# Interleaving the seven-product groups of the fast multiplication, with a third weight-form buffer, half-piece weight loads and a new chunk sequence

A Trainium2 kernel in Tile, reviewed for correctness before it was run.

## The reference

~~~python
import math
import jax, jax.numpy as jnp
from jax import lax
import numpy as np
D_MODEL = 1024
BATCH = 1
SEQ = 256
DEPTH = 1
HEAD_DIM = 128
MOBA_HEADS = 6
MOBA_BLOCK = 256
MOBA_TOPK = 3
MOBA_QCHUNK = 32
GMLP_GROUPS = 6
GMLP_GROUP_DIM = 128
GMLP_CHUNK = 128
XATTN_HEADS = 4
MEM_LEN = 256
ROPE_THETA = 500000.0
ROT_DIM = HEAD_DIM // 4
EPS = 1e-6
A_WIDTH = MOBA_HEADS * HEAD_DIM
B_WIDTH = GMLP_GROUPS * GMLP_GROUP_DIM
C_WIDTH = XATTN_HEADS * HEAD_DIM
IN_SPLITS = (A_WIDTH, A_WIDTH, A_WIDTH, A_WIDTH, B_WIDTH, B_WIDTH, B_WIDTH, C_WIDTH, C_WIDTH, D_MODEL, D_MODEL, D_MODEL)
IN_WIDTH = 4 * A_WIDTH + 3 * B_WIDTH + 2 * C_WIDTH + 3 * D_MODEL
kernel_name = "hybrid_moba_gmlp_xattn_gated_layer"
def rms_norm(x, g):
    xf = x.astype(jnp.float32)
    y = xf * lax.rsqrt(jnp.mean(xf * xf, axis=-1, keepdims=True) + EPS)
    return (y * g.astype(jnp.float32)).astype(x.dtype)
def layer_norm(x, g):
    xf = x.astype(jnp.float32)
    mu = jnp.mean(xf, axis=-1, keepdims=True)
    var = jnp.mean(jnp.square(xf - mu), axis=-1, keepdims=True)
    return ((xf - mu) * lax.rsqrt(var + EPS) * g.astype(jnp.float32)).astype(x.dtype)
def split_cols(t, widths):
    offs, acc = [], 0
    for w in widths[:-1]:
        acc += w
        offs.append(acc)
    return jnp.split(t, offs, axis=-1)
def partial_rope(x, pos):
    half = ROT_DIM // 2
    inv_freq = ROPE_THETA ** (-jnp.arange(0, ROT_DIM, 2, dtype=jnp.float32) / ROT_DIM)
    ang = pos.astype(jnp.float32)[:, None] * inv_freq[None, :]
    cos = jnp.cos(ang)[None, :, None, :].astype(x.dtype)
    sin = jnp.sin(ang)[None, :, None, :].astype(x.dtype)
    x1, x2, rest = x[..., :half], x[..., half:ROT_DIM], x[..., ROT_DIM:]
    return jnp.concatenate([x1 * cos - x2 * sin, x2 * cos + x1 * sin, rest], axis=-1)
def moba_attention(q, k, v):
    B, S, H, dh = q.shape
    n_blocks = -(-S // MOBA_BLOCK)
    k_sel_n = min(MOBA_TOPK, n_blocks)
    pad = n_blocks * MOBA_BLOCK - S
    scale = HEAD_DIM ** -0.5
    qh = jnp.transpose(q, (0, 2, 1, 3))
    kh = jnp.pad(jnp.transpose(k, (0, 2, 1, 3)), ((0, 0), (0, 0), (0, pad), (0, 0)))
    vh = jnp.pad(jnp.transpose(v, (0, 2, 1, 3)), ((0, 0), (0, 0), (0, pad), (0, 0)))
    k_blk = kh.reshape(B, H, n_blocks, MOBA_BLOCK, dh)
    v_blk = vh.reshape(B, H, n_blocks, MOBA_BLOCK, dh)
    k_mean = jnp.mean(k_blk.astype(jnp.float32), axis=3)
    b_ix = jnp.arange(B)[:, None, None, None]
    h_ix = jnp.arange(H)[None, :, None, None]
    blk_ids = jnp.arange(n_blocks)
    def chunk_fn(c):
        start = c * MOBA_QCHUNK
        qc = lax.dynamic_slice_in_dim(qh, start, MOBA_QCHUNK, axis=2)
        pos_q = start + jnp.arange(MOBA_QCHUNK)
        own = start // MOBA_BLOCK
        bs = jnp.einsum('bhqd,bhnd->bhqn', qc.astype(jnp.float32), k_mean)
        bs = jnp.where((blk_ids < own)[None, None, None, :], bs, -jnp.inf)
        _, sel_idx = lax.top_k(bs, k_sel_n)
        sel_valid = sel_idx < own
        k_sel = k_blk[b_ix, h_ix, sel_idx]
        v_sel = v_blk[b_ix, h_ix, sel_idx]
        lg_sel = jnp.einsum('bhqd,bhqkpd->bhqkp', qc, k_sel).astype(jnp.float32) * scale
        lg_sel = jnp.where(sel_valid[..., None], lg_sel, -jnp.inf)
        lg_sel = lg_sel.reshape(B, H, MOBA_QCHUNK, k_sel_n * MOBA_BLOCK)
        k_own = lax.dynamic_index_in_dim(k_blk, own, axis=2, keepdims=False)
        v_own = lax.dynamic_index_in_dim(v_blk, own, axis=2, keepdims=False)
        key_pos = own * MOBA_BLOCK + jnp.arange(MOBA_BLOCK)
        causal = key_pos[None, :] <= pos_q[:, None]
        lg_own = jnp.einsum('bhqd,bhpd->bhqp', qc, k_own).astype(jnp.float32) * scale
        lg_own = jnp.where(causal[None, None], lg_own, -jnp.inf)
        p = jax.nn.softmax(jnp.concatenate([lg_sel, lg_own], axis=-1), axis=-1).astype(v.dtype)
        p_sel = p[..., :k_sel_n * MOBA_BLOCK].reshape(B, H, MOBA_QCHUNK, k_sel_n, MOBA_BLOCK)
        p_own = p[..., k_sel_n * MOBA_BLOCK:]
        return (jnp.einsum('bhqkp,bhqkpd->bhqd', p_sel, v_sel)
                + jnp.einsum('bhqp,bhpd->bhqd', p_own, v_own))
    out = lax.map(chunk_fn, jnp.arange(S // MOBA_QCHUNK))
    return jnp.transpose(out, (1, 0, 3, 2, 4)).reshape(B, S, H * dh)
def gmlp_spatial_gate(u, v, ln_g, w_spatial, b_spatial):
    B, S, _ = v.shape
    vn = layer_norm(v, ln_g).reshape(B, S // GMLP_CHUNK, GMLP_CHUNK, GMLP_GROUPS, GMLP_GROUP_DIM)
    w_causal = jnp.tril(w_spatial)
    mixed = jnp.einsum('gts,bnsgd->bntgd', w_causal, vn) + jnp.transpose(b_spatial)[None, None, :, :, None]
    return u * mixed.reshape(B, S, B_WIDTH)
def memory_cross_attention(q, mem_n, w_mem_kv):
    B, S, _ = q.shape
    M = mem_n.shape[1]
    mk, mv = jnp.split(mem_n @ w_mem_kv, 2, axis=-1)
    qh = q.reshape(B, S, XATTN_HEADS, HEAD_DIM)
    kh = mk.reshape(B, M, XATTN_HEADS, HEAD_DIM)
    vh = mv.reshape(B, M, XATTN_HEADS, HEAD_DIM)
    lg = jnp.einsum('bshd,bmhd->bhsm', qh, kh).astype(jnp.float32) * (HEAD_DIM ** -0.5)
    p = jax.nn.softmax(lg, axis=-1).astype(q.dtype)
    return jnp.einsum('bhsm,bmhd->bshd', p, vh).reshape(B, S, C_WIDTH)
def setup_inputs(seed: int = 0) -> dict:
    key = jax.random.key(seed)
    ks = jax.random.split(key, 16)
    f32 = jnp.float32
    def nrm(k, shape, fan_in):
        return jax.random.normal(k, shape, f32) * (fan_in ** -0.5)
    def gain(k, shape):
        return 1.0 + 0.1 * jax.random.normal(k, shape, f32)
    return {
        "x": jax.random.normal(ks[0], (BATCH, SEQ, D_MODEL), f32),
        "mem": jax.random.normal(ks[1], (BATCH, MEM_LEN, D_MODEL), f32),
        "norm_g": gain(ks[2], (DEPTH, D_MODEL)),
        "mem_norm_g": gain(ks[3], (DEPTH, D_MODEL)),
        "final_norm_g": gain(ks[4], (D_MODEL,)),
        "w_in": nrm(ks[5], (DEPTH, D_MODEL, IN_WIDTH), D_MODEL),
        "w_mem_kv": nrm(ks[6], (DEPTH, D_MODEL, 2 * C_WIDTH), D_MODEL),
        "gmlp_ln_g": gain(ks[7], (DEPTH, B_WIDTH)),
        "w_spatial": nrm(ks[8], (DEPTH, GMLP_GROUPS, GMLP_CHUNK, GMLP_CHUNK), GMLP_CHUNK),
        "b_spatial": gain(ks[9], (DEPTH, GMLP_GROUPS, GMLP_CHUNK)),
        "w_branch_a": nrm(ks[10], (DEPTH, A_WIDTH, D_MODEL), A_WIDTH),
        "w_branch_b": nrm(ks[11], (DEPTH, B_WIDTH, D_MODEL), B_WIDTH),
        "w_branch_c": nrm(ks[12], (DEPTH, C_WIDTH, D_MODEL), C_WIDTH),
        "w_out": nrm(ks[13], (DEPTH, D_MODEL, D_MODEL), D_MODEL),
    }
def reference(x, mem, norm_g, mem_norm_g, final_norm_g, w_in, w_mem_kv, gmlp_ln_g,
              w_spatial, b_spatial, w_branch_a, w_branch_b, w_branch_c, w_out):
    B, S, _ = x.shape
    pos = jnp.arange(S)
    for layer in range(DEPTH):
        h = rms_norm(x, norm_g[layer])
        (qa, ka, va, ga, ub, vb, gb, qc, gc, ma, mb, mc) = split_cols(h @ w_in[layer], IN_SPLITS)
        qa = partial_rope(qa.reshape(B, S, MOBA_HEADS, HEAD_DIM), pos)
        ka = partial_rope(ka.reshape(B, S, MOBA_HEADS, HEAD_DIM), pos)
        va = va.reshape(B, S, MOBA_HEADS, HEAD_DIM)
        out_a = moba_attention(qa, ka, va) * jax.nn.silu(ga)
        out_b = gmlp_spatial_gate(ub, vb, gmlp_ln_g[layer], w_spatial[layer], b_spatial[layer]) * jax.nn.silu(gb)
        mem_n = rms_norm(mem, mem_norm_g[layer])
        out_c = memory_cross_attention(qc, mem_n, w_mem_kv[layer]) * jax.nn.silu(gc)
        y = (jax.nn.sigmoid(ma) * (out_a @ w_branch_a[layer])
             + jax.nn.sigmoid(mb) * (out_b @ w_branch_b[layer])
             + jax.nn.sigmoid(mc) * (out_c @ w_branch_c[layer]))
        x = x + y @ w_out[layer]
    return rms_norm(x, final_norm_g)
_drawn_inputs = setup_inputs
def setup_inputs(seed=0):
    import zlib
    import numpy as np
    out = dict(_drawn_inputs(seed))
    spreads = {}
    factors = {'mem_norm_g': 8.0, 'gmlp_ln_g': 2.676, 'b_spatial': 4.25}
    for name, (base, spread) in spreads.items():
        noise = np.random.default_rng([zlib.crc32(name.encode()), seed]).standard_normal(out[name].shape)
        drawn = base * np.exp(spread * noise) if base else spread * noise
        out[name] = __import__('jax').numpy.asarray(drawn.astype(out[name].dtype))
    for name, factor in factors.items():
        out[name] = (out[name] * factor).astype(out[name].dtype)
    return out
~~~

## The kernel before

This version passed the check below.

Parts that the change does not touch are left out, as marked.

~~~python
from contextlib import ExitStack
import numpy as np
import concourse.bass as bass
import concourse.tile as tile
from concourse import mybir
from concourse._compat import with_exitstack
from concourse.masks import make_identity
F32 = mybir.dt.float32
F32R = mybir.dt.float32r
BF16 = mybir.dt.bfloat16
AF = mybir.ActivationFunctionType
OP = mybir.AluOpType
AX = mybir.AxisListType
PSUM = bass.MemoryType.PSUM
D = 1024
S = 256
KD = D // 128
HA, GB, HC = 6, 6, 4
AW, BW, CW = 768, 768, 512
EPS = 1e-6
SCALE = 128 ** -0.5
NEG = -3.0e38
CH = 1024
PIECE = 2 * CH
NG = 2 * KD
SPAN = {"fea": 2.78, "st": 1.365}
AHEAD = 1.2
ORDER = (1, 2, 5, 3, 6, 7, 4)
FAST = 6
SEQUENCE = ("q0 . k0 . q1 . k1 . . q2 . k2 . q3 . . k3 . q4 . k4 . . q5 . k5 . ga0 . ga1 . ga2 . . ga3 . ga4 . ga5 . . "
            "gc0 . gc1 . gc2 . . gc3 . w00 w01 . . w10 w11 . . w02 w12 . . w03 w04 . . w05 w13 . . w14 w15 . . . w06 w07 "
            ". w16 w17")
def plan():
    p = [("mvk", 0), ("qc", 0)]
    st = [("st", (g, i)) for g in range(FAST) for i in ORDER]
    for what in SEQUENCE.split():
        if what == ".":
            p.append(st.pop(0))
        elif what[0] == "w":
            p.append(("br", (int(what[1]), int(what[2]))))
        else:
            p.append((what[:-1], int(what[-1])))
    assert not st, len(st)
    return p
TOK = ("qc",)
HALVES = [("v", 0), ("k", 0), ("v", 1), ("k", 1), ("v", 2), ("k", 2), ("v", 3), ("k", 3), ("v", 4), ("k", 4), ("v", 5),
          ("k", 5), ("k", 6), ("k", 7), ("v", 6), ("v", 7)]
PLAN = plan()
PE, DVE, ACT, POOL, QUEUE = range(5)
class Units:
    def __init__(self, start, ahead, margin):
        self.t, self.ahead, self.margin = [start] * 5, ahead, margin
        self.todo, self.end, self.pe, self.room = [], {}, {}, 0.0
    def add(self, name, e, us, fn, after=(), first=False, wait=0.0, due=10 ** 6):
        self.todo.insert(0 if first else len(self.todo), (name, e, us, fn, tuple(after), wait, due))
    def chain(self, name, *parts, after=(), due=10 ** 6, first=False):
        for i, (e, us, fn) in enumerate(parts):
            n = name if i == len(parts) - 1 else f"{name}.{i}"
            self.add(n, e, us, fn, after, due=due[i] if isinstance(due, list) else due, first=first)
            after = [n]
    def run(self, e, us, ready=0.0):
        tail = {DVE: 0.085, ACT: 0.1}.get(e, 0.0)
        self.t[e] = max(self.t[e], ready) + us - tail
        if e == POOL:
            self.t[DVE] += 0.4 * us
        return self.t[e] + tail
    def ready(self, after):
        return max([self.end[a] for a in after], default=0.0) + 0.1
    def fits(self, u, i, pe, now):
        name, e, us, fn, after, wait, due = u
        due = due if pe else min([due] + [int(self.pe[a]) + 4 for a in after if a in self.pe])
        if pe != (e == PE) or any(a not in self.end for a in after):
            return False
        if i >= due or e is None:
            return True
        if pe:
            return self.ready(after) + self.margin <= now
        if e == QUEUE:
            return self.ready(after) <= now
        lead = 0.5 if e == POOL else max(0.3, self.room - (2.4 if e == ACT else 1.3) - self.ahead - us)
        return self.t[e] <= now + lead and self.ready(after) <= max(now, self.t[e]) + 0.3
    def slot(self, i, pe):
        now, u = self.t[PE], True
        while u:
# ... lines 85 to 87 left out
            if u:
                self.todo.remove(u)
                name, e, us, fn, after, wait, due = u
                up = [self.pe[a] for a in after if a in self.pe and self.pe[a] % 1 == 0]
                if e == PE:
                    self.pe[name] = i
                elif up and e == ACT:
                    self.pe[name] = up[0] + 0.5
                at = self.ready(after)
                self.end[name] = (at if e is None else self.run(e, us, at)) + wait
                fn()
@with_exitstack
def tile_hybrid_layer(ctx: ExitStack, tc: tile.TileContext, mw, xT, mem, x, fin_g, ln_g, w, ws, w_sp, b_spt, rope, out):
    nc = tc.nc
    ctx.enter_context(tc.manual_schedule())
    const = ctx.enter_context(tc.tile_pool(name="const", bufs=1))
    act = ctx.enter_context(tc.tile_pool(name="act", bufs=1))
    wts = ctx.enter_context(tc.tile_pool(name="wts", bufs=1))
    work = ctx.enter_context(tc.tile_pool(name="work", bufs=2))
    psum = ctx.enter_context(tc.tile_pool(name="psum", bufs=1, space=PSUM))
    V = {}
    def slot_tile(name, shape, tag, dt=F32):
        V[name] = act.tile(shape, dt, name=name, tag=tag)
        return V[name]
    def pair(name, tag, n):
        t = slot_tile(name, [128, n, 2, S], tag, F32R)
        V[name + "h"], V[name + "l"] = t[:, :, 0, :], t[:, :, 1, :]
        return V[name + "h"], V[name + "l"]
    def bank():
        return psum.tile([128, 512], F32, name="aux", tag="aux", bufs=4)
    def acc_bank():
        return psum.tile([128, 512], F32, name="acc", tag="acc", bufs=4)
    def tsl(t):
        return slice(t * 128, (t + 1) * 128)
    def hsl(h):
        return slice(h * 128, (h + 1) * 128)
    LOPAD = 64
    RAW, SPL, LEAD, JT = 3, 5, 4, 1
    raw, hi, lo = {}, {}, {}
    chunks = []
    for name, g in PLAN:
        if name == "mvk":
            chunks += [("mvk", HALVES[2 * i], HALVES[2 * i + 1]) for i in range(KD)]
        elif name in TOK:
            chunks += [("tok", name, g * 512, 2 * i) for i in range(4)]
        elif name == "st":
            chunks += [("st", *g, i) for i in range(2)]
        elif name == "br":
            chunks.append(("br", *g))
        else:
            chunks.append(("fea", name, g))
    n_br = len(chunks)
    at_br = {k[1:]: i for i, k in enumerate(chunks) if k[0] == "br"}
    for kh in range(2):
        for c in range(2):
            chunks += [("out", c, kh * 4), ("out", c, kh * 4 + 2)]
    PLAIN = [c for c, k in enumerate(chunks) if k[0] != "st"]
    place = {c: divmod(m, 2) for m, c in enumerate(PLAIN)}
    def raw_alloc(j):
        raw[j] = wts.tile([128, PIECE], F32, name="raw", tag="raw", bufs=RAW)
    def load_part(j, a, b):
        src = bass.AP(tensor=w.tensor, offset=w.offset + j * 128 * PIECE + a, ap=[[PIECE, 128], [1, b - a]])
        nc.sync.dma_start(raw[j][:, a:b], src)
    def load(j):
        raw_alloc(j)
        parts = 2 if 12 <= j < 21 else 1
        for i in range(parts):
            load_part(j, i * PIECE // parts, (i + 1) * PIECE // parts)
    def block(g, i, h):
        return bass.AP(tensor=ws.tensor, offset=ws.offset + (4 * g + i) * 128 * PIECE + h * CH, ap=[[PIECE, 128], [1, CH]])
    def form_tile(i):
        if f"form{i}" not in V:
            V[f"form{i}"] = (wts if i == 0 else act).tile([128, PIECE], F32, name=f"form{i}", tag=("f0", "mr")[i])
        return V[f"form{i}"]
    def form_half(i, h):
        return form_tile(i)[:, h * CH:(h + 1) * CH]
    def form_load(i, g, b, h):
        nc.sync.dma_start(form_half(i, h), block(g, b, h))
    def form_add(i, g, b, h):
        nc.gpsimd.dma_start(form_half(i, h), block(g, b, h), accum_op=OP.add)
    def form_sum(i, g, b, h):
        nc.vector.tensor_tensor(form_half(i, h), form_half(i, h), form_half(1 - i, h), OP.add)
        U.run(DVE, 1.23)
    FORMS = {1: (0, 0), 5: (0, 1), 6: (0, 3), 4: (0, 2), 2: (1, 2), 7: (1, 1), 3: (1, 3)}
    def buf(g, i):
        return FORMS[i][0] ^ (g % 2)
    HOW = {5: (form_add, 8.0), 7: (form_add, 8.0), 4: (form_add, 8.0), 6: (form_sum, 1.5)}
    def split_alloc(c):
        if "hi" not in V:
            for n, pad in (("hi", 0), ("lo", LOPAD)):
                if pad:
                    wts.tile([128, pad], F32, name=n + "pad", tag=n + "pad")
                V[n] = wts.tile([128, SPL, CH], F32R, name=n, tag=n)
        hi[c], lo[c] = V["hi"][:, c % SPL, :], V["lo"][:, c % SPL, :]
    def source(c):
        if c in place:
            q, h = place[c]
            return raw[q][:, h * CH:(h + 1) * CH]
        _, g, i, h = chunks[c]
        return form_half(buf(g, i), h)
    def split_hi(c, a=0, b=CH):
        nc.scalar.activation(hi[c][:, a:b], source(c)[:, a:b], AF.Copy)
    def split_lo(c, a=0, b=CH):
        nc.vector.tensor_tensor(lo[c][:, a:b], source(c)[:, a:b], hi[c][:, a:b].bitcast(F32),
                                OP.subtract)
    def split(c):
        split_alloc(c)
        split_hi(c)
        split_lo(c)
    def split2(src, dh, dl):
        nc.scalar.activation(dh, src, AF.Copy)
        nc.vector.tensor_tensor(dl, src, dh.bitcast(F32), OP.subtract)
    XW = S + 512
    st = [act.tile([128, NG + 4 * XW], F32, name="st0", tag="p1"), act.tile([128, 4 * XW], F32, name="st1", tag="p2")]
    gain = st[0][:, 0:NG]
    gains = const.tile([128, NG], F32, name="gains")
    def st_k(k, a, b):
        o = (NG if k < 4 else 0) + (k % 4) * XW
        return st[k // 4][:, o + a:o + b]
    def load_st(queue, k, a, b):
        o = 0 if k < 4 else -NG - 4 * XW
        row, at = (NG + XW, 0) if k == 0 else (XW, 128 * (NG + k * XW))
        a, b = (a and a + NG, b + NG) if k == 0 else (a, b)
        src = bass.AP(tensor=mw.tensor, offset=mw.offset + at + a, ap=[[row, 128], [1, b - a]])
        o += NG + k * XW if k else 0
        queue.dma_start(st[k // 4][:, o + a:o + b], src)
    def mem_k(k):
        return st_k(k, 0, S)
    def load_wk(queue, k):
        src = bass.AP(tensor=w.tensor, offset=w.offset + (2 + k // 4) * 128 * PIECE + (k % 4) * 512,
                      ap=[[PIECE, 128], [1, 512]])
        queue.dma_start(raw[2 + k // 4][:, (k % 4) * 512:(k % 4) * 512 + 512], src)
    def load_x(parts=1):
        slot_tile("xk", [128, 2, D], "xr")
        for i in range(parts):
            rows = slice(2 * i // parts, 2 * (i + 1) // parts)
            nc.sync.dma_start(V["xk"][:, rows, :], x[:, rows, :])
    def load_x_row(t):
        if t == 0:
            slot_tile("xk", [128, 2, D], "mr")
        nc.sync.dma_start(V["xk"][:, t, :], x[:, t, :])
    def load_xt(i):
        if i == 0:
            slot_tile("xt", [128, KD, S], "xr")
        nc.sync.dma_start(V["xt"][:, 4 * i:4 * i + 4, :], xT[:, 4 * i:4 * i + 4, :])
    raw_alloc(2)
    raw_alloc(3)
    load_st(nc.sync, 0, 0, S + 256)
    load_st(nc.scalar, 0, S + 256, XW)
# ... lines 237 to 242 left out
    load_xt(0)
    raw_alloc(4)
    load_part(4, 0, CH)
    load_xt(1)
    load_part(4, CH, PIECE)
    def load_mem():
        for t, g in enumerate(("och", "ocl")):
            slot_tile(f"mm{t}", [128, D], g)
            nc.sync.dma_start(V[f"mm{t}"], mem[:, t, :])
    ones = const.tile([128, 128], F32R, name="ones")
    eps = const.tile([128, 1], F32, name="eps")
    ident = const.tile([128, 128], F32, name="ident")
# ... lines 255 to 259 left out
    warm = nc.const_aps.tensor(1.0, (128, 512), BF16)
    wp = bank()
    for n in 8 * [512]:
        nc.tensor.matmul(wp[:, 0:n], warm[:, 0:128], warm[:, 0:n], start=True, stop=True)
    mh, ml = pair("m", "x2", KD)
    rstd = const.tile([128, 2], F32, name="rstd")
    rstm = const.tile([128, 2], F32, name="rstm")
    ssx = const.tile([128, 2], F32, name="ssx")
    ssm = const.tile([128, 2], F32, name="ssm")
    bc = {}
    def row_squares(src, acc):
        nc.scalar.activation(src, src, AF.Square, accum_out=acc)
    rts = const.tile([128, 4], F32, name="rts")
    def rms_rows(acc, dst, rt):
        return (ACT, 0.35, lambda: nc.scalar.activation(rt, acc, AF.Sqrt, bias=eps, scale=1.0 / D)), \
            (DVE, 0.2, lambda: nc.vector.reciprocal(dst, rt))
    def rms_diag(r, name):
        bc["d" + name] = dg = work.tile([128, 2, 2, 128], F32R, name="dg", tag="jt", bufs=JT)
# ... lines 278 to 286 left out
    def rms_out(name):
        bc[name] = work.tile([128, S], F32, name="bc", tag="ssq", bufs=1)
# ... lines 289 to 311 left out
    def split_mvk(c):
        split_alloc(c)
        for k in {6: (6, 7), 7: ()}.get(c, (c,)):
            split_mem(k, c in (0, 2))
        for i in range(2):
# ... lines 317 to 321 left out
    nc.vector.tensor_copy(gains, gain)
    acc = {}
    U = Units(4.5, AHEAD, 1.8)
    now = [0]
# ... lines 326 to 331 left out
    def sub_lo(dl, p, dh):
        nc.vector.tensor_tensor(dl, p, dh.bitcast(F32), OP.subtract)
    def later(name, e, us, fn, *args, after=(), due=10 ** 6):
        U.add(name, e, us, lambda: fn(*args), after=list(after) + [f"c{now[0]}"], first=True, due=due)
    sig = {}
    def mm_tok(c):
        _, name, o, k0 = chunks[c]
        if k0 == 0:
            acc[name] = [bank(), acc_bank()]
        for j, (w, m) in enumerate(((hi, V["nh"]), (hi, V["nl"]), (lo, V["nh"]))):
            for i in range(2):
                k = k0 + i
                for h in range(HC):
                    nc.tensor.matmul(acc[name][h // 2][:, h % 2 * S:h % 2 * S + S], w[c][:, i * 512 + h * 128:i * 512 + h * 128 + 128],
                                     m[:, k, :], start=k + j + h % 2 == 0, stop=k0 + 2 == KD and i + j + h % 2 == 4,
                                     skip_group_check=True)
        if k0 + 2 == KD:
            cross_tile()
            for h in range(0, HC, 2):
                nc.scalar.activation(V["cx"][:, 0, h:h + 2, :].rearrange("p a b -> p (a b)"), acc[name][h // 2], AF.Copy)
                U.end[f"qc{h}"] = U.end[f"qc{h + 1}"] = U.run(ACT, 0.5, U.end[f"c{c}"])
            for h in (1, 3):
                cross_split(0, "qc", h, ["mrow"], c + 6)
    def mm_mvk(c):
        if c == 0:
            acc["mv", 0] = [bank(), bank()]
            acc["mk"] = [acc_bank() for _ in range(HC)]
        if c == 6:
            rms_bcast("x")
            U.end["xrms.1"] = U.t[PE]
            U.slot(6, False)
        for i, (what, k) in enumerate(chunks[c][1:]):
            wh, wl = (x[c][:, i * 512:(i + 1) * 512] for x in (hi, lo))
            if what == "v":
                parts = (((mh, wh, 0, 256), (mh, wh, 256, 512)) if k == 0 else ((mh, wh, 0, 512),)) \
                    + ((ml, wh, 0, 512), (mh, wl, 0, 512))
                for n, (src, wt, a, b) in enumerate(parts):
                    for t in range(2):
                        nc.tensor.matmul(acc["mv", 0][t][:, a:b], src[:, k, tsl(t)], wt[:, a:b], start=k + n == 0,
                                         stop=k == KD - 1 and n == len(parts) - 1)
            else:
                long = [(p, wh[:, hsl(h)], V["m"][:, k].rearrange("p a s -> p (a s)")) for h, p in enumerate(acc["mk"])]
                short = [(p[:, 0:S], wl[:, hsl(h)], mh[:, k, :]) for h, p in enumerate(acc["mk"])]
                for j, (p, wt, m) in enumerate(short + long if k == KD - 1 else long + short):
                    nc.tensor.matmul(p, wt, m, start=k == 0 and j < HC, stop=k == KD - 1 and j >= HC)
        if chunks[c][2] == ("k", KD - 1):
            for h in range(HC):
                join_half("mk", h, c, acc["mk"][h])
        if c == KD - 1:
            U.add("mve", ACT, 1.25, evict_mv, after=["mrow", f"c{c}"], first=True)
    def sums(i):
        n = V["xt"]
        a11, a12, a21, a22 = (n[:, 4 * k:4 * k + 4, tsl(t)] for t in range(2) for k in range(2))
        o, x, y, op = ((a22, a21, a22, OP.subtract), (a21, a11, a21, OP.subtract), (a11, a22, a11, OP.subtract),
                       (a12, a11, a12, OP.add))[i]
        nc.vector.tensor_tensor(o, x, y, op)
    def sums_hi(i):
        if "sh" not in V:
            pair("s", "x2", KD)
        nc.scalar.activation(V["sh"][:, 4 * i:4 * i + 4, :], V["xt"][:, 4 * i:4 * i + 4, :], AF.Copy)
    def sums_lo(i):
        ks = slice(4 * i, 4 * i + 4)
        sub_lo(V["sl"][:, ks, :], V["xt"][:, ks, :], V["sh"][:, ks, :])
    GATE = {3: 0, 4: 1, 5: 2}
    VUG = {(0, 0): ("vv", 0), (0, 1): ("vv", 512), (1, 0): ("ug", 0), (1, 1): ("vv", 1024), (2, 0): ("ug", 512), (2, 1): ("ug", 1024)}
    TOKENS = {1: ("n", 0, 0), 2: ("n", 4, 0), 3: ("s", 4, 0), 4: ("n", 4, 1), 5: ("s", 4, 1), 6: ("s", 0, 0),
              7: ("s", 0, 1)}
    def block_of(g, o, t):
        if g in GATE:
            return sig[2 * GATE[g] + o][:, t, :]
        n, a = VUG[g, o]
        return V[n][:, t, a:a + 512]
    def mm_st(c):
        _, g, i, half = chunks[c]
        src, k0, t = TOKENS[i]
        sh, sl = V[src + "h"], V[src + "l"]
        key = ("st", g, "a" if i in (1, 6, 7, 4) else "b")
        first = half == 0 and i in (1, 2, 5)
        if first:
            acc[key] = acc_bank() if g < 4 else bank()
        p = acc[key]
        gi = GATE.get(g)
        if i == 1 and half == 0:
            if gi == 0:
                for o in range(2):
                    slot_tile(f"sig{o}", [128, 2, 512], f"sg{o}")
                    sig[o] = V[f"sig{o}"]
            elif gi:
                t2 = slot_tile(f"sigs{gi}", [128, 2, 2, 512], ("p2", "p1")[gi - 1])
                for o in range(2):
                    sig[2 * gi + o] = t2[:, o]
            elif g < 2:
                n = ("vv", "ug")[g]
                t2 = slot_tile(n, [128, 2, 1536], n)
                V[n[0] + "a"], V[n[0] + "b"] = t2[:, :, 0:768], t2[:, :, 768:1536]
        for a in range(2):
            k = 2 * half + a
            for j, (x, wt) in enumerate(((sh, hi), (sh, lo), (sl, hi))):
                nc.tensor.matmul(p, x[:, k0 + k, tsl(t)], wt[c][:, a * 512:(a + 1) * 512],
                                 start=first and a + j == 0, stop=half == 1 and a + j == 3, skip_group_check=True)
        if half == 0:
            return
        c11, c21, c12, c22 = (block_of(g, o, t) for o in ((0, 1) if g < FAST - 1 else (1, 0)) for t in range(2))
        if i in (1, 5, 6, 4):
            dst = {1: c11, 5: c22, 6: c21, 4: c21}[i]
            nc.scalar.activation(dst, p, AF.Copy)
            U.end[f"p{g}{i}"] = U.run(ACT, 0.62, U.end[f"c{c}"])
            if i == 6:
                b = acc["st", g, "b"]
                later(f"w12_{g}", DVE, 0.7, lambda: nc.vector.tensor_tensor(c12, b, c21, OP.subtract),
                      after=[f"p{g}6"], due=c + 2)
        elif i == 2:
            later(f"w11_{g}", DVE, 0.7, lambda: nc.vector.tensor_tensor(c11, p, c11, OP.add), due=c + 2)
        elif i == 7:
            later(f"w22_{g}", DVE, 0.7, lambda: nc.vector.tensor_tensor(c22, c22, p, OP.subtract), due=c + 1)
        def gate(o, after, due):
            y = sig[2 * gi + o]
            U.add(f"sgm{g}{o}", ACT, 1.1, lambda: nc.scalar.activation(y, y, AF.Sigmoid), after=["silu"] + after, due=due)
        if g == FAST - 1 and i == 7:
            gate(0, [f"w12_{g}", f"w22_{g}"], at_br[0, 7])
        elif g == FAST - 1 and i == 4:
            gate(1, [f"w11_{g}", f"p{g}4"], at_br[1, 7])
            pair("y", "n2", KD)
        elif gi is not None and i == 4:
            for o in range(2):
                gate(o, [f"w11_{g}", f"w12_{g}", f"w22_{g}", f"p{g}4"], at_br[o, 3 * gi + 2] - 1)
    def cross_tile():
        if "cx" not in V:
            slot_tile("cx", [128, 3, HC, S], "p2")
    def evict_mv():
        cross_tile()
        for t in range(2):
            h = V["cx"][:, 2, 2 * t:2 * t + 2, :].rearrange("p a b -> p (a b)")
            nc.scalar.activation(h, acc["mv", 0][t], AF.Copy, scale=rstm[:, t:t + 1])
    def mm_fea(c):
        _, name, h = chunks[c]
        src = V["n"]
        p = acc_bank()
        pa, pb = p[:, 0:S], p[:, S:2 * S]
        long = [(p, hi[c][:, hsl(k)], src[:, k].rearrange("p a s -> p (a s)")) for k in range(KD)]
        short = [(pa, lo[c][:, hsl(k)], src[:, k, 0, :]) for k in range(KD)]
        passes = short + long if place[c][1] else long + short
        for i, (o, wt, m) in enumerate(passes):
            nc.tensor.matmul(o, wt, m, start=i == 0, stop=i == len(passes) - 1, skip_group_check=True)
        join_half(name, h, c, p)
    def cross_split(i, name, h, after, due):
# ... lines 478 to 480 left out
        def hi_part():
            if n + "h" not in V:
                slot_tile(n + "h", [128, HC, S], high, F32R)
                slot_tile(n + "l", [128, HC, S], low, F32R)
# ... lines 485 to 488 left out
    def join_half(name, h, c, p):
# ... lines 490 to 500 left out
        if name in ("q", "k"):
            if name == "q" and h == 0:
                slot_tile("qk", [128, HA, 2, S], "p1")
            join(V["qk"][:, h, int(name == "k"), :])
# ... lines 505 to 519 left out
    mask = const.tile([128, 256], F32, name="mask")
# ... lines 521 to 598 left out
    ST = {}
    def softmax_max(mx):
        nm = work.tile([128, 2], F32, name="nm", tag="nm", bufs=4)
        nc.vector.tensor_scalar(nm, mx, -SCALE, None, op0=OP.mult)
        return nm
    def softmax_exp(kind, h):
        nm, srcs = ST[kind + "m", h]
        sm = work.tile([128, 2], F32, name="sm", tag="sm", bufs=4)
        p = ST.get((kind + "s", h, "p"))
        if p is None:
            p = work.tile([128, 512], F32, name="p", tag="p", bufs=3)
# ... lines 610 to 614 left out
    def softmax_sum(kind, h):
        ST[kind + "r", h] = work.tile([128, 2], F32, name="rc", tag="rc", bufs=3)
# ... lines 617 to 627 left out
    def a_max(h):
        ps = ST["as", h]
        ST["as", h, "p"] = sc = work.tile([128, 512], F32, name="p", tag="p", bufs=3)
        mx = work.tile([128, 2], F32, name="mx", tag="mx", bufs=3)
# ... lines 632 to 640 left out
    def a_pT_out(h):
        ST["aT", h] = work.tile([128, 384], F32, name="pt", tag="pt", bufs=3)
# ... lines 643 to 653 left out
    b_col = const.tile([128, GB], F32, name="b_col")
    lst = const.tile([128, 2, 2], F32, name="lst")
    lrs = const.tile([128, 2], F32, name="lrs")
    lrt = const.tile([128, 2], F32, name="lrt")
    def ln_stats():
        for t in range(2):
            st = work.tile([128, 2, 6], F32, name="bst", tag="bst")
# ... lines 661 to 664 left out
    HEADS = [f"as{h}" for h in range(HA)] + [f"cs{h}" for h in range(HC)]
# ... lines 666 to 679 left out
    def c_max(h):
        ps = ST["cs", h]
        mx = work.tile([128, 2], F32, name="mx", tag="mx", bufs=3)
# ... lines 683 to 688 left out
    def c_pT_out(h):
        ST["cT", h] = work.tile([128, 512], F32, name="pt", tag="pt", bufs=3)
# ... lines 691 to 755 left out
    def alloc(*specs):
        def fn():
            for s in specs:
                slot_tile(*s)
# ... lines 760 to 789 left out
    for i in range(2):
# ... lines 791 to 793 left out
        two_split(f"ocT{i}", lambda hs=hs: (V["oc"][:, hs, :], V["och"][:, hs, :], V["ocl"][:, hs, :]),
                  [f"gc_{i}", "ocTa"], due=at_br[0, 6] - 2)
    U.add("fin", None, 0, load_fin, after=[f"c{n_br - 2}"], wait=8.0)
    BR = [("a", k) for k in range(HA)] + [("b", k) for k in range(GB)] + [("c", k) for k in range(HC)]
    def y_units(half, i, after):
        k = slice(4 * half + 2 * i, 4 * half + 2 * i + 2)
        def turn():
            ST["y", half, i] = bank()
            transpose4(ST["y", half, i], [sig[half][:, t, hsl(2 * i + a)] for a in range(2) for t in range(2)])
            split2(ST["y", half, i].rearrange("p (k s) -> p k s", k=2), V["yh"][:, k, :], V["yl"][:, k, :])
            U.run(DVE, 0.7, U.run(ACT, 0.62, U.t[PE]))
        U.add(f"yt{half}{i}", PE, 0.44, turn, after=after, due=n_br + 1 if half else at_br[1, 6])
    def mm_br(c):
        _, half, part = chunks[c]
        for i in range(2):
            br, k = BR[2 * part + i]
            n, gi = {"a": (HA, 0), "b": (GB, 2), "c": (HC, 4)}[br]
            sh, sl = (V["ah"], None) if br == "a" else (V[f"o{br}h"], V[f"o{br}l"])
            if k == 0:
                acc[br, half] = [acc_bank(), acc_bank()]
            for t in range(2):
                low = sl[:, k, tsl(t)] if sl is not None else V["al"][k // 2][:, k % 2, tsl(t)]
                mm3(acc[br, half][t], sh[:, k, tsl(t)], low, hi[c][:, i * 512:(i + 1) * 512],
                    lo[c][:, i * 512:(i + 1) * 512], k == 0, k == n - 1)
        if k == n - 1:
            for t in range(2):
                y, sg = (sig[g + half][:, t, :] for g in (0, gi))
                nc.vector.tensor_tensor(sg, acc[br, half][t], sg, OP.mult)
                if br != "a":
                    nc.vector.tensor_tensor(y, y, sg, OP.add)
# ... lines 824 to 827 left out
    ss = const.tile([128, 2, 4], F32, name="ss")
    fb = const.tile([128, 4], F32, name="fb")
    def residual_parts():
        V["identr"] = work.tile([128, 128], F32R, name="identr", tag="ssq", bufs=1)
        nc.scalar.activation(V["identr"], ident, AF.Copy)
        xks = work.tile([128, 2, 256], F32R, name="xks", tag="jt", bufs=JT)
        V["xks"] = [xks[:, i, :] for i in range(2)]
        split2(V["xk"][:, 1, 768:D], *V["xks"])
    def mm_out(c, t, a=0, b=512):
        _, col, k0 = chunks[c]
        n = (col, t, a if (col, t) == (1, 1) else 0)
        last = n == (1, 1, 256)
        if n not in acc:
            acc[n] = bank() if col else acc_bank()
            if last:
                for i, part in enumerate(V["xks"]):
                    nc.tensor.matmul(acc[n][:, a:b], V["identr"], part, start=i == 0, stop=False)
        for i in range(2):
            k = k0 + i
            mm3(acc[n][:, a:b], V["yh"][:, k, tsl(t)], V["yl"][:, k, tsl(t)],
                hi[c][:, i * 512 + a:i * 512 + b], lo[c][:, i * 512 + a:i * 512 + b], k == 0 and not last, k == KD - 1)
    def out_part(col, t, a, b, i):
        z = V["xk"][:, t, col * 512 + a:col * 512 + b]
        if (col, t, a) == (1, 1, 256):
            z = acc[col, t, a][:, a:b]
        else:
            nc.vector.tensor_tensor(z, acc[col, t, a][:, a:b], z, OP.add)
        jk = work.tile([128, 512], F32, name="jk", tag="p", bufs=3)
        nc.scalar.activation(jk[:, 0:b - a], z, AF.Square, accum_out=ss[:, t, i:i + 1])
    def out_gain(t, a, b):
        z = V["xk"][:, t, a:b]
        nc.gpsimd.tensor_tensor(z, z, V["fing"][:, a:b], OP.mult)
    def out_bias(t, n):
        s = ss[:, t, 0:1]
        if n == 3:
            nc.vector.tensor_tensor(fb[:, 2:3], s, ss[:, t, 1:2], OP.add)
            s = fb[:, 2:3]
        nc.vector.tensor_scalar(fb[:, t:t + 1], s, 1.0 / D, EPS, op0=OP.mult, op1=OP.add)
    def out_store(t, n):
        rt = work.tile([128, 1], F32, name="rt1", tag="rt1")
        nc.scalar.activation(rt, ss[:, t, n - 1:n], AF.Sqrt, bias=fb[:, t:t + 1], scale=1.0 / D)
        rf = work.tile([128, 1], F32, name="rf", tag="rf")
        nc.vector.reciprocal(rf, rt)
        z = V["xk"][:, t, :]
        last = acc[1, 1, 256][:, 256:512] if t else z[:, 768:D]
        nc.scalar.activation(z[:, 0:208], z[:, 0:208], AF.Copy, scale=rf)
        nc.vector.tensor_scalar(z[:, 208:512], z[:, 208:512], rf, None, op0=OP.mult)
        nc.sync.dma_start(out[:, t, 0:512], z[:, 0:512])
        nc.scalar.activation(z[:, 512:768], z[:, 512:768], AF.Copy, scale=rf)
        nc.vector.scalar_tensor_tensor(z[:, 768:D], last, rf, V["fing"][:, 768:D], op0=OP.mult, op1=OP.mult)
        nc.sync.dma_start(out[:, t, 512:D], z[:, 512:D])
    dma, ready, free = {}, {}, [[6, 6], [9, 9]]
    pace = lambda c: 5.0 + sum(SPAN.get(k[0], 2.73) for k in chunks[:c])
    for c in range(n_br):
        if chunks[c][0] == "st":
            _, g, i, h = chunks[c]
            b = buf(g, i)
            fn, us = HOW.get(i, (form_load, 5.0))
            at = free[1 - b][h] if i == 6 else free[b][h] + (i not in HOW)
            dma.setdefault(at, []).append((fn, b, g, FORMS[i][1], h))
            ready[c] = pace(at) + us
            free[b][h] = c + 1 - LEAD
    for c in range(n_br + 4):
        now[0] = c
        if c == n_br:
            nc.scalar.preload_act_table(AF.Sqrt)
            residual_parts()
        if c == n_br - 8:
            load_x()
        s = c + (LEAD if c > 9 else 3)
        for fn, *args in dma.pop(c, []):
            fn(*args)
        U.room = sum(SPAN.get(k[0], 2.73) for k in chunks[c:c + LEAD])
        U.slot(c, False)
        if c in (7, 8):
            split_lo(2 * c - 6)
            U.end[f"s{2 * c - 6}"] = U.run(DVE, 1.23, U.t[ACT])
        for e in {5: (), 6: (), 7: (9,), 8: (11,), 9: (12, 13)}.get(c, (s,) if s > 3 else ()):
            if chunks[e][0] == "st":
                came = ready[e]
            else:
                came = {4: 24.0, 5: 25.5}.get(e // 2, 0.0)
            (split_mvk if e < KD else split)(e)
            U.end[f"s{e}"] = U.run(DVE, 1.23, U.run(ACT, 1.05, max(U.end.get(f"c{e - SPL}", 0), came)))
        if c in (6, 7):
            split_alloc(2 * c - 4)
            split_hi(2 * c - 4)
            U.run(ACT, 1.05, (23.5, 28.0)[c - 6])
        s += c == 9
        if place.get(s, (0, 0))[1]:
            q = place[s][0] + 2
            if 4 < q < len(PLAIN) // 2:
                load(q)
            if q == 6:
                load_mem()
        kind = chunks[c][0]
        U.end[f"c{c}"] = U.run(PE, SPAN.get(kind, 2.73), U.end.get(f"s{c}", 0.0))
        if kind == "mvk":
            mm_mvk(c)
        elif kind == "tok":
            mm_tok(c)
        elif kind == "fea":
            mm_fea(c)
        elif kind == "br":
            mm_br(c)
        elif kind == "st":
            mm_st(c)
        else:
            mm_out(c, 0)
            for a, b in (((0, 256), (256, 512)) if chunks[c][1] else ((0, 512),)):
                mm_out(c, 1, a, b)
        U.slot(c, True)
    assert not U.todo, [u[0] for u in U.todo]
    c0 = n_br + 4
    for col in range(2):
        for i in range(2):
            mm_out(c0 + 2 * col + i, 0)
        out_part(col, 0, 0, 512, col)
# ... lines 946 to 962 left out
def kernel(x, mem, norm_g, mem_norm_g, final_norm_g, w_in, w_mem_kv, gmlp_ln_g, w_spatial, b_spatial,
# ... lines 964 to 983 left out
    cols = {"q": col["qa"], "k": col["ka"], "ga": col["ga"], "qc": col["qc"], "gc": col["gc"], "mk": wkv[:, :CW], "mv": wkv[:, CW:],
            "st": np.concatenate([vv[:, :1024], ug[:, :512], vv[:, 1024:], ug[:, 512:], col["ma"], col["mb"], col["mc"]],
                                 axis=1)}
    parts, two = [], []
    ws = np.stack([tok(cols["st"][:, (2 * g + n) * 512:(2 * g + n + 1) * 512]).reshape(2, -1)[k]
                   for g in range(FAST) for k in range(2) for n in ((0, 1) if g < FAST - 1 else (1, 0))])
    for name, g in PLAN:
        if name in ("st", "br"):
            if name == "br":
                two.append(br[g].reshape(128, -1))
        elif name == "mvk":
            parts += [tok(cols["mv"]), tok(cols["mk"])]
        elif name in TOK:
            parts.append(tok(cols[name][:, g * 512:(g + 1) * 512]))
        else:
            two.append(cols[name][:, g * 128:(g + 1) * 128].reshape(KD, 128, 128).transpose(1, 0, 2).reshape(128, -1))
        if len(two) == 2:
            parts.append(np.stack(two, axis=1).reshape(-1))
            two = []
    w = np.concatenate(parts + [wo.reshape(-1)])
    gains = np.concatenate([np.asarray(norm_g)[0].reshape(KD, 128).T, np.asarray(mem_norm_g)[0].reshape(KD, 128).T],
                           axis=1)
    first = w[:2 * 128 * PIECE].reshape(2, 128, 4, 512).transpose(1, 0, 2, 3).reshape(128, KD, 512)
    mw = np.concatenate([tr(mem), first], axis=2)
    mw = [np.concatenate([gains, mw[:, 0]], axis=1)] + [mw[:, k] for k in range(1, KD)]
# ... lines 1009 to 1012 left out
    rope = np.tile(np.stack([np.concatenate([cs, cs]), np.concatenate([-sn, sn])], axis=1), (4, 1, 1))
# ... lines 1014 to 1027 left out
    for nm, a in arrays.items():
        feed[f"in_{nm}_dram"] = a
        args.append(nc.dram_tensor(f"in_{nm}_dram", a.shape, mybir.dt.from_np(a.dtype), kind="ExternalInput").ap())
    args.append(nc.dram_tensor("out_0_dram", (128, 2, D), F32, kind="ExternalOutput").ap())
# ... lines 1032 to 1037 left out
~~~

## The change

The change overlaps neighbouring groups of the seven-product multiplication: products 7 and 4 of one group now run after product 1 of the next, so each weight sum has longer to form. A third form buffer takes over `raw2` once the early pieces are consumed. Plain weights are then streamed by halves through `raw0` and `raw1`, each half reloaded when its old chunk has been split. Product 2 gets its own PSUM key and bank, because it now runs between products 5 and 3.

~~~diff
--- before.py
+++ after.py
@@ -24,16 +24,20 @@
 PIECE = 2 * CH
 NG = 2 * KD
 SPAN = {"fea": 2.78, "st": 1.365}
 AHEAD = 1.2
-ORDER = (1, 2, 5, 3, 6, 7, 4)
 FAST = 6
-SEQUENCE = ("q0 . k0 . q1 . k1 . . q2 . k2 . q3 . . k3 . q4 . k4 . . q5 . k5 . ga0 . ga1 . ga2 . . ga3 . ga4 . ga5 . . "
-            "gc0 . gc1 . gc2 . . gc3 . w00 w01 . . w10 w11 . . w02 w12 . . w03 w04 . . w05 w13 . . w14 w15 . . . w06 w07 "
+SEQUENCE = (". q0 . k0 q1 . k1 . q2 . k2 . q3 . k3 . q4 . k4 . q5 . k5 . . ga0 . ga1 . ga2 . ga3 . . ga4 . ga5 . gc0 . . "
+            "gc1 . gc2 . gc3 . . w00 . w01 . w10 . . w11 . w02 . w12 . . w03 . w04 . w13 . . w14 . w05 . w15 . w06 w07 "
             ". w16 w17")
+def products():
+    p = [(0, i) for i in (1, 2, 5, 3, 6)]
+    for g in range(1, FAST):
+        p += [(g, 1), (g - 1, 7), (g - 1, 4)] + [(g, i) for i in (5, 2, 3, 6)]
+    return p + [(FAST - 1, 7), (FAST - 1, 4)]
 def plan():
     p = [("mvk", 0), ("qc", 0)]
-    st = [("st", (g, i)) for g in range(FAST) for i in ORDER]
+    st = [("st", p) for p in products()]
     for what in SEQUENCE.split():
         if what == ".":
             p.append(st.pop(0))
         elif what[0] == "w":
@@ -121,9 +125,9 @@
         return slice(t * 128, (t + 1) * 128)
     def hsl(h):
         return slice(h * 128, (h + 1) * 128)
     LOPAD = 64
-    RAW, SPL, LEAD, JT = 3, 5, 4, 1
+    SPL, LEAD, JT = 5, 4, 1
     raw, hi, lo = {}, {}, {}
     chunks = []
     for name, g in PLAN:
         if name == "mvk":
@@ -143,36 +147,55 @@
             chunks += [("out", c, kh * 4), ("out", c, kh * 4 + 2)]
     PLAIN = [c for c, k in enumerate(chunks) if k[0] != "st"]
     place = {c: divmod(m, 2) for m, c in enumerate(PLAIN)}
     def raw_alloc(j):
-        raw[j] = wts.tile([128, PIECE], F32, name="raw", tag="raw", bufs=RAW)
+        n = f"raw{j - 2 if j < 5 else (j - 5) % 2}"
+        if n not in V:
+            V[n] = wts.tile([128, PIECE], F32, name=n, tag=n)
+        raw[j] = V[n]
     def load_part(j, a, b):
         src = bass.AP(tensor=w.tensor, offset=w.offset + j * 128 * PIECE + a, ap=[[PIECE, 128], [1, b - a]])
         nc.sync.dma_start(raw[j][:, a:b], src)
-    def load(j):
-        raw_alloc(j)
-        parts = 2 if 12 <= j < 21 else 1
-        for i in range(parts):
-            load_part(j, i * PIECE // parts, (i + 1) * PIECE // parts)
+    def load(m):
+        q, h = divmod(m, 2)
+        if 4 < q < len(PLAIN) // 2:
+            raw_alloc(q)
+            load_part(q, h * CH, (h + 1) * CH)
     def block(g, i, h):
         return bass.AP(tensor=ws.tensor, offset=ws.offset + (4 * g + i) * 128 * PIECE + h * CH, ap=[[PIECE, 128], [1, CH]])
-    def form_tile(i):
-        if f"form{i}" not in V:
-            V[f"form{i}"] = (wts if i == 0 else act).tile([128, PIECE], F32, name=f"form{i}", tag=("f0", "mr")[i])
-        return V[f"form{i}"]
     def form_half(i, h):
-        return form_tile(i)[:, h * CH:(h + 1) * CH]
+        n = ("form0", "form1", "raw2")[i]
+        if n not in V:
+            V[n] = (wts if i == 0 else act).tile([128, PIECE], F32, name=n, tag=("f0", "mr")[i])
+        return V[n][:, h * CH:(h + 1) * CH]
     def form_load(i, g, b, h):
         nc.sync.dma_start(form_half(i, h), block(g, b, h))
     def form_add(i, g, b, h):
         nc.gpsimd.dma_start(form_half(i, h), block(g, b, h), accum_op=OP.add)
     def form_sum(i, g, b, h):
-        nc.vector.tensor_tensor(form_half(i, h), form_half(i, h), form_half(1 - i, h), OP.add)
+        nc.vector.tensor_tensor(form_half(i, h), form_half(i, h), form_half(b, h), OP.add)
         U.run(DVE, 1.23)
-    FORMS = {1: (0, 0), 5: (0, 1), 6: (0, 3), 4: (0, 2), 2: (1, 2), 7: (1, 1), 3: (1, 3)}
     def buf(g, i):
-        return FORMS[i][0] ^ (g % 2)
-    HOW = {5: (form_add, 8.0), 7: (form_add, 8.0), 4: (form_add, 8.0), 6: (form_sum, 1.5)}
+        return 2 if i in (3, 7) else (g + (i == 2)) % 2
+    def form_ops():
+        free = {(b, h): t for b, t in enumerate((6, 9, 8)) for h in range(2)}
+        for c in range(n_br):
+            if chunks[c][0] != "st":
+                continue
+            _, g, i, h = chunks[c]
+            b, done = buf(g, i), c + 1 - LEAD
+            if i in (1, 2, 3):
+                at, us = free[b, h], 6.0
+                dma.setdefault(at, []).append((form_load, b, g, {1: 0, 2: 2, 3: 3}[i], h))
+            elif i == 6:
+                at, us = free[b, h], 1.5
+                dma.setdefault(at, []).append((form_sum, b, g, 2, h))
+                free[2, h] = max(free[2, h], at)
+            else:
+                at, us = free[b, h], 9.0
+                dma.setdefault(at, []).append((form_add, b, g, {5: 1, 7: 1, 4: 2}[i], h))
+            ready[c] = pace(at) + us
+            free[b, h] = done
     def split_alloc(c):
         if "hi" not in V:
             for n, pad in (("hi", 0), ("lo", LOPAD)):
                 if pad:
@@ -404,12 +427,12 @@
     def mm_st(c):
         _, g, i, half = chunks[c]
         src, k0, t = TOKENS[i]
         sh, sl = V[src + "h"], V[src + "l"]
-        key = ("st", g, "a" if i in (1, 6, 7, 4) else "b")
+        key = ("st", g, "a" if i in (1, 6, 7, 4) else "c" if i == 2 else "b")
         first = half == 0 and i in (1, 2, 5)
         if first:
-            acc[key] = acc_bank() if g < 4 else bank()
+            acc[key] = acc_bank() if g < 4 and i != 2 else bank()
         p = acc[key]
         gi = GATE.get(g)
         if i == 1 and half == 0:
             if gi == 0:
@@ -875,19 +898,11 @@
         nc.sync.dma_start(out[:, t, 0:512], z[:, 0:512])
         nc.scalar.activation(z[:, 512:768], z[:, 512:768], AF.Copy, scale=rf)
         nc.vector.scalar_tensor_tensor(z[:, 768:D], last, rf, V["fing"][:, 768:D], op0=OP.mult, op1=OP.mult)
         nc.sync.dma_start(out[:, t, 512:D], z[:, 512:D])
-    dma, ready, free = {}, {}, [[6, 6], [9, 9]]
+    dma, ready = {}, {}
     pace = lambda c: 5.0 + sum(SPAN.get(k[0], 2.73) for k in chunks[:c])
-    for c in range(n_br):
-        if chunks[c][0] == "st":
-            _, g, i, h = chunks[c]
-            b = buf(g, i)
-            fn, us = HOW.get(i, (form_load, 5.0))
-            at = free[1 - b][h] if i == 6 else free[b][h] + (i not in HOW)
-            dma.setdefault(at, []).append((fn, b, g, FORMS[i][1], h))
-            ready[c] = pace(at) + us
-            free[b][h] = c + 1 - LEAD
+    form_ops()
     for c in range(n_br + 4):
         now[0] = c
         if c == n_br:
             nc.scalar.preload_act_table(AF.Sqrt)
@@ -913,13 +928,12 @@
             split_alloc(2 * c - 4)
             split_hi(2 * c - 4)
             U.run(ACT, 1.05, (23.5, 28.0)[c - 6])
         s += c == 9
-        if place.get(s, (0, 0))[1]:
-            q = place[s][0] + 2
-            if 4 < q < len(PLAIN) // 2:
-                load(q)
-            if q == 6:
+        if s in place:
+            q, h = place[s]
+            load(2 * q + h + 4)
+            if (q, h) == (4, 1):
                 load_mem()
         kind = chunks[c][0]
         U.end[f"c{c}"] = U.run(PE, SPAN.get(kind, 2.73), U.end.get(f"s{c}", 0.0))
         if kind == "mvk":
~~~

## The check

The check is the build for the chip, then a run in the instruction-level simulator with its race detector on. The run must end, and the outputs must be finite and agree with the reference within bounds. The ways it can end:

A. it passes
B. a data race: two accesses to the same memory (SBUF, PSUM or DRAM) that nothing orders, a PSUM bank conflict among them
C. a semaphore race: a wait that different increments can meet, or an increment or clear that is not ordered with a wait and can change what the wait sees
D. deadlock or hang: instructions wait on each other for ever, whether the build finds the cycle, the simulator stops, or the run times out
E. NaN or inf turns up in an output or on the way
F. wrong values: finite, but they differ from the reference by more than the check allows
G. a read of memory that was never written or still holds another tile's data, or an access out of bounds
H. the build refuses the kernel: no space, an operand or instruction that the hardware rules do not allow, or a check of the builder such as low-precision accumulation
I. the chip stops the program with an error

## The review, before the run

**PSUM banks of tag "acc" (least trust).** `aux` and `acc` have four one-bank slots each, which is all eight banks of PSUM.

`acc[key] = acc_bank() if g < 4 and i != 2 else bank()` puts the "a" bank of group 3 on `acc`. That bank is opened by (3,1) and accumulated by (3,6), (3,7) and (3,4). It is free only after the ACT copy that follows (3,4).

Counting the dots of the new `SEQUENCE`:
- Dots 20 to 26 are (3,1), (2,7), (2,4), (3,5), (3,2), (3,3), (3,6).
- `w00` follows dot 26. Dot 27 is (4,1), then `w01`. Dot 28 is (3,7), then `w10`. Dot 29 is (3,4).

`mm_br` takes `acc[br, half] = [acc_bank(), acc_bank()]` at `k == 0`. `w00` therefore opens two banks that live until `w02`, and `w10` opens two more that live until `w12`. Both are written inside `w10`, by the `for t in range(2)` loop.

At `w10` the demand is group 3's "a" bank, two for half 0 and two for half 1. That is five tiles on four slots.

Every release that could help, (3,4), `w02` or `w12`, comes later on the PE, and `tc.manual_schedule()` suggests that the written order is kept. The second matmul target of `w10` would then wait for instructions queued behind it.

In the old sequence 28 dots stood before `w00`. Groups 0 to 3 were finished there, and `g < 4` was the right bound.

**Form buffer 0, first group.** The sequence now starts with ".", so (0,1) is chunks 12 and 13. `form_ops` sets `done = c + 1 - LEAD`, which is 9 for chunk 12, so the add for (0,5) half 0 is queued at trip 9.

Trip 9 is also where `9: (12, 13)` splits chunk 12, and `dma.pop(c, [])` runs before the splits. Chunk 12 would read block 0 plus block 1. The old first product was chunk 13 with `done` 10, which was safe. This gives finite wrong values if the build succeeds.

**`raw0` half 0.** At c=7, s=10, so `load(14)` goes to piece 7 half 0, which is `raw0`. That half still holds chunk 10 (piece 5).

Trip 7 does only `split_hi(10)`. `split_lo(10)` comes at trip 8 and would subtract `hi` from the new piece. Tile orders the accesses as written, so this is also a wrong value (in qc) and not a race.

**Checked and found sound.**
- Other half loads, from m = 11 on: `load(m + 4)` overwrites the half of plain chunk m after that chunk's split in the same trip. Chunks 11 and 14 onward hold.
- `raw2` as form 2: chunks 8 and 9 are fully split in trip 7, and the first load is at trip 8.
- `form_sum`: (g,3) is loaded before the sum. The add for 7 comes no earlier than the sum, through `max(free[2, h], at)`.
- Product 2's buffer `(g + 1) % 2` is free after (g-1,4), and (g+1,1) loads after product 2's split.
- Key "c" keeps product 2 from replacing the 5+3 accumulation in "b".
- The 42 dots match the 42 products, so `assert not st` holds.
- SBUF size is unchanged: three named raw tiles replace three rotating ones.
- Gate deadlines: (3,4) precedes `w02`, (4,4) precedes `w05`, and (5,7) precedes `w07`.
- No new operand kinds. The accumulating DMAs stay on the GpSimd queue, as the Trainium skill's page "DMA: Bandwidth & Descriptors" requires.

**Doubt.** If the scheduler may move (3,4) ahead of the stalled `w10` matmuls, the slots resolve. The two overwritten weight halves then decide the result. The extra `aux` bank for product 2 adds a little more slot risk.

A 2%, B 2%, C 1%, D 60%, E 1%, F 29%, G 2%, H 3%, I 0%.

Forecast: D.

## The result

The version deadlocked.

~~~text
DeadlockException: Deadlock detected!
Tile acc_2008 (needed by I-2012, InstMatmult from kernel.py::350) is waiting for a slot of tag 'acc' (without tag= or offset=, a tile's tag is its name) of pool 'psum' (bufs=4); all of that tag's slots are held by acc_1649, acc_1926, acc_1927, acc_2007.
If the tiles on a line above must be live at the same time, raise bufs= for their tag or give some of them another tag.
  line 1046, in kernel: with tile.TileContext(nc) as tc:
~~~

## The repair

A later version passed the same check. Against the failing version:

~~~diff
--- before.py
+++ after.py
@@ -176,19 +176,19 @@
         U.run(DVE, 1.23)
     def buf(g, i):
         return 2 if i in (3, 7) else (g + (i == 2)) % 2
     def form_ops():
         free = {(b, h): t for b, t in enumerate((6, 9, 8)) for h in range(2)}
         for c in range(n_br):
             if chunks[c][0] != "st":
                 continue
             _, g, i, h = chunks[c]
-            b, done = buf(g, i), c + 1 - LEAD
+            b, done = buf(g, i), max(10, c + 1 - LEAD)
             if i in (1, 2, 3):
                 at, us = free[b, h], 6.0
                 dma.setdefault(at, []).append((form_load, b, g, {1: 0, 2: 2, 3: 3}[i], h))
             elif i == 6:
                 at, us = free[b, h], 1.5
                 dma.setdefault(at, []).append((form_sum, b, g, 2, h))
                 free[2, h] = max(free[2, h], at)
             else:
                 at, us = free[b, h], 9.0
@@ -425,19 +425,19 @@
         n, a = VUG[g, o]
         return V[n][:, t, a:a + 512]
     def mm_st(c):
         _, g, i, half = chunks[c]
         src, k0, t = TOKENS[i]
         sh, sl = V[src + "h"], V[src + "l"]
         key = ("st", g, "a" if i in (1, 6, 7, 4) else "c" if i == 2 else "b")
         first = half == 0 and i in (1, 2, 5)
         if first:
-            acc[key] = acc_bank() if g < 4 and i != 2 else bank()
+            acc[key] = acc_bank() if g < 3 and i != 2 else bank()
         p = acc[key]
         gi = GATE.get(g)
         if i == 1 and half == 0:
             if gi == 0:
                 for o in range(2):
                     slot_tile(f"sig{o}", [128, 2, 512], f"sg{o}")
                     sig[o] = V[f"sig{o}"]
             elif gi:
                 t2 = slot_tile(f"sigs{gi}", [128, 2, 2, 512], ("p2", "p1")[gi - 1])
@@ -902,19 +902,19 @@
     dma, ready = {}, {}
     pace = lambda c: 5.0 + sum(SPAN.get(k[0], 2.73) for k in chunks[:c])
     form_ops()
     for c in range(n_br + 4):
         now[0] = c
         if c == n_br:
             nc.scalar.preload_act_table(AF.Sqrt)
             residual_parts()
         if c == n_br - 8:
-            load_x()
+            load_x(2)
         s = c + (LEAD if c > 9 else 3)
         for fn, *args in dma.pop(c, []):
             fn(*args)
         U.room = sum(SPAN.get(k[0], 2.73) for k in chunks[c:c + LEAD])
         U.slot(c, False)
         if c in (7, 8):
             split_lo(2 * c - 6)
             U.end[f"s{2 * c - 6}"] = U.run(DVE, 1.23, U.t[ACT])
         for e in {5: (), 6: (), 7: (9,), 8: (11,), 9: (12, 13)}.get(c, (s,) if s > 3 else ()):
@@ -924,21 +924,22 @@
                 came = {4: 24.0, 5: 25.5}.get(e // 2, 0.0)
             (split_mvk if e < KD else split)(e)
             U.end[f"s{e}"] = U.run(DVE, 1.23, U.run(ACT, 1.05, max(U.end.get(f"c{e - SPL}", 0), came)))
         if c in (6, 7):
             split_alloc(2 * c - 4)
             split_hi(2 * c - 4)
             U.run(ACT, 1.05, (23.5, 28.0)[c - 6])
         s += c == 9
         if s in place:
-            q, h = place[s]
-            load(2 * q + h + 4)
-            if (q, h) == (4, 1):
+            m = PLAIN.index(s)
+            for n in {10: (), 11: (14, 15)}.get(m, (m + 4,)):
+                load(n)
+            if m == 9:
                 load_mem()
         kind = chunks[c][0]
         U.end[f"c{c}"] = U.run(PE, SPAN.get(kind, 2.73), U.end.get(f"s{c}", 0.0))
         if kind == "mvk":
             mm_mvk(c)
         elif kind == "tok":
             mm_tok(c)
         elif kind == "fea":
             mm_fea(c)
~~~

## Which parts matter

Each of these was run through the same check:

- the repair without its part at lines 911 to 911 (from `load_x()`) of the failing version: passed the check
- only the part of the repair at lines 434 to 434 (from `acc[key] = acc_bank() if g < 4 and i != 2 else bank()`) of the failing version: gave wrong values ("output 0 (1, 256, 1024): relative error 8.974e-01 (under 2e-2 is asked for); farthest at (0, 19, 905): -2.4939980506896973 for 2.9589877128601074")
- the repair without its part at lines 185 to 185 (from `b, done = buf(g, i), c + 1 - LEAD`) of the failing version: gave wrong values ("output 0 (1, 256, 1024): relative error 6.776e-02 (under 2e-2 is asked for); farthest at (0, 121, 699): 2.0576088428497314 for 1.532845377922058")
- the repair without its part at lines 933 to 935 (from `q, h = place[s]`) of the failing version: gave wrong values ("output 0 (1, 256, 1024): relative error 8.946e-01 (under 2e-2 is asked for); farthest at (0, 19, 905): -2.4843926429748535 for 2.9589877128601074")
- only the part of the repair at lines 185 to 185 (from `b, done = buf(g, i), c + 1 - LEAD`) of the failing version: deadlocked, as before
- only the part of the repair at lines 911 to 911 (from `load_x()`) of the failing version: deadlocked, as before

## Why

The fault is the bank choice in `mm_st`: `acc[key] = acc_bank() if g < 4 and i != 2 else bank()`. Together with the new order of products, it keeps one `acc` slot occupied across the point where the branch matmuls need all four.

**Order of events.** In the new `SEQUENCE`, dots 20 to 26 are (3,1), (2,7), (2,4), (3,5), (3,2), (3,3), (3,6). Then come `w00`, (4,1), `w01`, (3,7), `w10`, (3,4).

- Holder: group 3's "a" bank is first written at (3,1). Products 6, 7 and 4 add to it, and its last reader is `nc.scalar.activation(dst, p, AF.Copy)` after (3,4).
- `w00` takes two banks through `acc[br, half] = [acc_bank(), acc_bank()]`. They are read out after `w02`.
- Waiter: `w10` takes two more banks, which live until `w12`. The first gets the fourth slot and the second finds none.

Group 3's "b" bank is also on `acc`. Its reader `w12_3` carries `due=c + 2`, so it is written before `w10` and no longer counts.

In code order (3,1) precedes `w10`, and `w10` precedes (3,4). The second bank of `w10` waits for the "a" bank, which is released only after (3,4), behind `w10` on the same engine. `w02` and `w12` are later still.

The tool's list fits. The consecutive pairs acc_1926, acc_1927 and acc_2007, acc_2008 match the paired allocation in `mm_br`. In the printed code, the only two such pairs that can be open with a third `acc` tile still live are those of `w00` and `w10`. That leaves acc_1649 as the older single bank of group 3.

Before the change, 28 dots stood before `w00`. That is four whole groups, so `g < 4` held no bank there. The new order interleaves groups and shifts the dots, but the bound stayed.

**The repair.** `g < 3` moves group 3's "a" and "b" banks to `aux`, so `w00` and `w10` together need exactly four `acc` slots. This is a cure, not a silenced check. With this part alone the build no longer deadlocks, while the 185 and 911 parts alone still deadlock.

That run gave wrong values, because two separate faults lay behind the deadlock:

- `done = c + 1 - LEAD` is 9 for chunk 12. The accumulating load for (0,5) half 0 was therefore written in trip 9, ahead of that trip's split of chunk 12. `max(10, ...)` changes only chunk 12. Without it the relative error is 6.776e-02.
- In trip 7, `s` is 10 and `load(14)` refilled half 0 of `raw0`. `split_lo(10)` reads that half only in trip 8. The repair holds loads 14 and 15 until `m` is 11, after that read. Without it the relative error is 8.946e-01.

`load_x(2)` has nothing to do with any of this: the repair passes without it. The smallest repair shown to pass is therefore the other three parts.

**Not settled.** The 933 part alone was not run, but it touches no PSUM. The parts of the kernel left out may hide other users of `aux`, so its spare room is shown by the runs that built with `g < 3`, not by the printed code. The wrong-value runs give sizes of error; the paths above come from reading the code.

## On a chip

The build stops, so nothing reaches a chip. An order emitted with this wait would hang there too, by the code: the tensor engine would wait for a slot that can come free only after a later matmul of its own, and the Trainium skill's page "TensorE: Matmul & The Clock Gate" says matmuls start and finish in program order. The two faults behind it are ordering faults in the code and, by inference, would give wrong numbers on a chip as well; no chip run is shown.

## The review in hindsight

The review was right. The deciding step was to lay the 42 dots against `products()` and place (3,4) at dot 29, after `w10`. It then counted banks at that point: "group 3's "a" bank, two for half 0 and two for half 1. That is five tiles on four slots." The tool's list of four holders and one waiter has that shape.

It also found both faults that the deadlock covered: the add for (0,5) at trip 9 and `load(14)` over chunk 10. The runs of parts show each one gives wrong values by itself.

One gap: group 3's "b" bank is also an `acc` tile, and the review never said why it is free by `w10`. `due=c + 2` on `w12_3` closes that.

## What to carry to other kernels

When a change reorders or interleaves work, count again every bound that picks a buffer by group number, such as `g < 4`, because it may encode where a group used to end. List the live tiles of each tag at the point of highest demand, and check that the release each new tile waits for does not depend on work that stands later in the queue of the engine that waits. A deadlock found at build time can cover faults of value: after the bank fix alone, two early DMA writes still gave wrong results, so check each such write against the last read of the bytes it changes.
